# A change to a kernel

A Trainium2 kernel in raw Bass for eight cores. Each change is traced through the code before it is run; then its result is given, and at the end why.

## The inputs

From the reference program:

~~~python
D_MODEL = 1024
BATCH = 1
SEQ = 2048
DEPTH = 1
DN_HEADS = 4
DN_HEAD_DIM = 128
DN_WIDTH = DN_HEADS * DN_HEAD_DIM
CONV_WIDTH = 4
CHUNK = 64
DA_HEADS = 4
DA_QK_DIM = 64
DA_V_DIM = 2 * DA_QK_DIM
DA_WIDTH = DA_HEADS * DA_V_DIM
DA_QK_WIDTH = DA_HEADS * 2 * DA_QK_DIM
LAYER_INDEX = 0
LAMBDA_INIT = 0.8 - 0.6 * math.exp(-0.3 * LAYER_INDEX)
Q_BLOCK = 128
EPS = 1e-6
NEG_INF = -1e30
IN_SPLITS = (3 * DN_WIDTH, DN_WIDTH, DN_HEADS, DN_HEADS,
             DA_QK_WIDTH, DA_QK_WIDTH, DA_WIDTH, DA_WIDTH,
             D_MODEL, D_MODEL)
N_IN = sum(IN_SPLITS)
IN_SPLIT_IDX = [int(i) for i in np.cumsum(IN_SPLITS)[:-1]]
kernel_name = "hybrid_gdn_diffattn_gated_merge"
_drawn_inputs = setup_inputs
def setup_inputs(seed: int = 0) -> dict:
    key = jax.random.key(seed)
    ks = jax.random.split(key, 20)
    nrm = lambda k, shape, s: jax.random.normal(k, shape, jnp.float32) * s
    dt = jnp.exp(jax.random.uniform(ks[5], (DN_HEADS,), jnp.float32,
                                    math.log(1e-3), math.log(1e-1)))
    return {
        "x": nrm(ks[0], (BATCH, SEQ, D_MODEL), 1.0),
        "norm_w": 1.0 + nrm(ks[1], (D_MODEL,), 0.02),
        "w_in": nrm(ks[2], (D_MODEL, N_IN), D_MODEL ** -0.5),
        "conv_w": nrm(ks[3], (CONV_WIDTH, 3 * DN_WIDTH), CONV_WIDTH ** -0.5),
        "a_log": jnp.log(jax.random.uniform(ks[4], (DN_HEADS,), jnp.float32, 1.0, 16.0)),
        "dt_bias": dt + jnp.log(-jnp.expm1(-dt)),
        "dn_norm_w": 1.0 + nrm(ks[6], (DN_HEAD_DIM,), 0.02),
        "q_norm_w": 1.0 + nrm(ks[7], (DA_QK_DIM,), 0.02),
        "k_norm_w": 1.0 + nrm(ks[8], (DA_QK_DIM,), 0.02),
        "lambda_q1": nrm(ks[9], (DA_QK_DIM,), 0.1),
        "lambda_k1": nrm(ks[10], (DA_QK_DIM,), 0.1),
        "lambda_q2": nrm(ks[11], (DA_QK_DIM,), 0.1),
        "lambda_k2": nrm(ks[12], (DA_QK_DIM,), 0.1),
        "da_norm_w": 1.0 + nrm(ks[13], (DA_V_DIM,), 0.02),
        "w_out_a": nrm(ks[14], (DN_WIDTH, D_MODEL), DN_WIDTH ** -0.5),
        "w_out_b": nrm(ks[15], (DA_WIDTH, D_MODEL), DA_WIDTH ** -0.5),
        "w_out": nrm(ks[16], (D_MODEL, D_MODEL), D_MODEL ** -0.5),
    }
def setup_inputs(seed=0):
    import zlib
    import numpy as np
    out = dict(_drawn_inputs(seed))
    spreads = {}
    factors = {'norm_w': 3.575,
     'dn_norm_w': 27.694,
     'q_norm_w': 8.0,
     'k_norm_w': 8.0,
     'lambda_q1': 28.768,
     'lambda_k1': 43.231,
     'lambda_k2': 34.456,
     'da_norm_w': 35.109,
     'lambda_q2': 8.0}
    for name, (base, spread) in spreads.items():
        noise = np.random.default_rng([zlib.crc32(name.encode()), seed]).standard_normal(out[name].shape)
        drawn = base * np.exp(spread * noise) if base else spread * noise
        out[name] = __import__('jax').numpy.asarray(drawn.astype(out[name].dtype))
    for name, factor in factors.items():
        out[name] = (out[name] * factor).astype(out[name].dtype)
    return out
~~~

## The kernel

This version passes the check below. Parts that the changes do not touch are left out, as marked.

~~~python
from contextlib import ExitStack
import numpy as np
import concourse.bass as bass
from concourse import mybir
F32 = mybir.dt.float32
F32R = mybir.dt.float32r
BF16 = mybir.dt.bfloat16
ALU = mybir.AluOpType
ACT = mybir.ActivationFunctionType
AX_X = mybir.AxisListType.X
P = 128
CORES = 8
# ... lines 13 to 20 left out
TT = SEQ // P
OT = OWN // P
NB = 512
TG = SEQ // NB
# ... lines 25 to 43 left out
class Constants:
    MADE = ("ident", "tri_incl", "ident_b")
    def __init__(self, nc, k, ins, ctx):
        self.nc, self.k, self.ins = nc, k, ins
        sem = lambda n: ctx.enter_context(nc.semaphore("const_" + n))
# ... lines 49 to 58 left out
    def pool(self, pool):
# ... lines 60 to 64 left out
        nc.gpsimd.affine_select(out=k.ident[:, :], in_=k.ident[:, :], compare_op=ALU.not_equal, fill=1.0,
                                base=0, pattern=[[-1, P]], channel_multiplier=1).then_inc(s_made, 1)
        nc.gpsimd.affine_select(out=k.tri_incl[:, :], in_=k.tri_incl[:, :], compare_op=ALU.is_ge, fill=0.0,
                                base=0, pattern=[[1, P]], channel_multiplier=-1).then_inc(s_made, 1)
# ... lines 69 to 74 left out
class Stored:
    def __init__(self, nc, ctx):
        sem = lambda n: ctx.enter_context(nc.semaphore("stored_" + n))
        self.norm, self.v, self.convs = ([sem(f"{n}{i}") for i in range(2)] for n in ("keys_queries", "values", "convs"))
        self.rows = [sem(f"rows{i}") for i in range(4)]
# ... lines 80 to 83 left out
class Decay:
    V = ("bias", "neg", "abs", "max0", "one_plus", "g_pos", "g", "b_plus", "beta")
    A = ("exp_a", "exp_abs", "exp_b", "ln", "eg", "erest", "elast")
    def __init__(self, nc, k, ins, ctx, ps):
        self.nc, self.k, self.ins, self.ps = nc, k, ins, ps
        sem = lambda n: ctx.enter_context(nc.semaphore("dc_" + n))
        sb = lambda n, s: ctx.enter_context(nc.sbuf_tensor("dc_" + n, s, F32))
# ... lines 91 to 93 left out
        self.s_ld, self.s_v, self.s_a, self.s_mm, self.s_m = (sem(n) for n in ("loaded", "vector_done", "scalar_done", "summed", "masks"))
# ... lines 95 to 97 left out
    def pool_masks(self, pool):
# ... lines 99 to 102 left out
        nc.gpsimd.affine_select(out=gt[:, :], in_=gt[:, :], compare_op=ALU.is_gt, fill=0.0, base=0,
                                pattern=[[-1, P]], channel_multiplier=1).then_inc(self.s_m, 1)
# ... lines 105 to 150 left out
def pool_pair_mask(nc, k, pool, s_m, room):
# ... lines 152 to 154 left out
    nc.gpsimd.affine_select(out=not_up, in_=not_up, compare_op=ALU.is_gt, fill=NEG, base=0,
                            pattern=[[1, P]], channel_multiplier=-1).then_inc(s_m, 1)
# ... lines 157 to 159 left out
def phase_attn_proj(nc, k, ins, h_hi, h_lo, w_in, q_s, k_s, v_s):
# ... lines 161 to 163 left out
    PIECE = 2
# ... lines 165 to 175 left out
    with ExitStack() as ctx:
        const = Constants(nc, k, ins, ctx)
        sem = lambda n: ctx.enter_context(nc.semaphore("ap_" + n))
        sb = lambda n, s, d=F32: ctx.enter_context(nc.sbuf_tensor("ap_" + n, s, d))
# ... lines 180 to 216 left out
        def _(sp):
            def load_w(cat):
                for j in range(PIECES):
                    rows = slice(j * PIECE, (j + 1) * PIECE)
# ... lines 221 to 264 left out
        def _(pool):
# ... lines 266 to 278 left out
        def _(act):
# ... lines 280 to 344 left out
        def _(dve):
# ... lines 346 to 415 left out
        def _(pe):
            def transpose(n):
                m = order[n]
                pe.wait_ge(s_kn, m + 1)
                if m >= 2:
                    pe.wait_ge(s_lo, m - 1)
                for h in range(HEADS):
                    last = nc.tensor.transpose(psT[:, m % 2, h * P:(h + 1) * P], kn[:, m % 2, h * P:(h + 1) * P], k.ident[:, :])
                last.then_inc(s_tr, 1)
# ... lines 425 to 435 left out
            for n, (cat, t) in enumerate(tiles):
                rows = slice(t * P, (t + 1) * P)
# ... lines 438 to 449 left out
                for c in range(KT):
                    if n == first_of[cat] and c % PIECE == 0:
                        pe.wait_ge(s_wlo, cat * PIECES + c // PIECE + 1)
                    stat = (h_hi[:, c, rows], h_lo[:, c, rows])
# ... lines 454 to 468 left out
def phase_chan_proj(nc, k, h_hi, h_lo, w_in, a_s, qa_s, z_s, g_s):
# ... lines 470 to 501 left out
        for there, group in ((turn.new_weights, tiles), (turn.conv, convs), (turn.conv and (turn.own or turn.tile < HEADS), normed),
                             (not turn.conv, gate_rows), (not turn.own, kv_units), (turn.own, own_units)):
# ... lines 504 to 507 left out
    with ExitStack() as ctx:
        sem = lambda n: ctx.enter_context(nc.semaphore("cp_" + n))
        sb = lambda n, s, d=F32: ctx.enter_context(nc.sbuf_tensor("cp_" + n, s, d))
# ... lines 511 to 519 left out
        s_m = sem("mask_step")
# ... lines 521 to 523 left out
        s_w = k.s_chan
        s_whi, s_wlo, s_mm = sem("w_hi_ready"), sem("w_lo_ready"), sem("projected")
        s_tap3, s_conv, s_silu, s_tr = sem("last_tap"), sem("tap_added"), sem("activated"), sem("transposed")
        s_sq, s_ss, s_ms, s_rs = sem("squared"), sem("summed"), sem("mean_ready"), sem("rnorm_ready")
        s_krs, s_out = sem("key_factor"), sem("out_ready")
        s_tanh, s_row, s_st, s_str = sem("tanh_ready"), sem("gate_ready"), k.s_stored.convs, k.s_stored.rows
        block = ctx.enter_context(nc.Block())
        w_v = w_in.rearrange("(c p) n -> p c n", p=P)
        weights = lambda turn: [t[:, turn.tile % RING] for t in ((own_hi, own_lo) if turn.own else (kv_hi, kv_lo))]
        tile_no = {(t.own, t.tile): p for p, t in enumerate(tiles)}
        def bank(turn, back=0, start=0):
            at = turn.lead - back + start
# ... lines 536 to 541 left out
        def _(sp):
# ... lines 543 to 547 left out
            sp.sem_clear(k.spent)
# ... lines 549 to 551 left out
            for u in range(len(turns) + LAG + 1):
# ... lines 553 to 558 left out
                if done.conv:
                    v = number(convs, done)
                    sp.wait_ge(s_out, v + 1)
                    dst = qa_s[done.tile] if done.own else a_s[done.tile, done.group * NB:(done.group + 1) * NB, :]
                    sp.dma_start(dst.rearrange("(b p) d -> p b d", p=P), out_t[:, v % 2, 0:done.width // P]).then_inc(s_st[v % 2], 16)
                else:
                    r = number(gate_rows, done)
                    sp.wait_ge(s_row, r + 1)
# ... lines 567 to 571 left out
        def _(pool):
            for m, turn in enumerate(normed):
                pool.wait_ge(s_ms, m + 1)
                if m >= 2:
                    pool.wait_ge(s_out, number(convs, normed[m - 2]) + 1)
                b = turn.width // P
                nc.gpsimd.tensor_tensor(rs[:, m % 2, 0:b], ss[:, m % 2, 0:b], k.minus_half[:, 0:b], ALU.pow).then_inc(s_rs, 1)
            pool_pair_mask(nc, k, pool, s_m, mask_room)
        @block.scalar
        def _(act):
# ... lines 582 to 608 left out
            def gate(turn):
# ... lines 610 to 613 left out
                if r < KV:
                    nc.scalar.activation(row[:, r % ROWS], bank(turn), ACT.Silu).then_inc(s_row, 1)
# ... lines 616 to 636 left out
        def _(dve):
# ... lines 638 to 642 left out
            def add_taps(turn):
                v = number(convs, turn)
                dve.wait_ge(s_tap3, v + 1)
                for i in range(HALO):
# ... lines 647 to 650 left out
                    part = acc[:, v % 2, start:turn.width]
                    nc.vector.scalar_tensor_tensor(part, bank(turn, back, start), taps[:, tap_tile(turn), TAPS - 1 - back:TAPS - back],
                                                   part, ALU.mult, ALU.add).then_inc(s_conv, 1)
            def norm_scale(turn):
# ... lines 655 to 658 left out
                nc.vector.tensor_reduce(ss[:, m % 2, 0:b], sq[:, m % 2, 0:turn.width].rearrange("p (b d) -> p b d", d=HEAD), AX_X,
                                        ALU.add).then_inc(s_ss, 1)
                dve.wait_ge(s_ss, m + 1)
                nc.vector.tensor_scalar(ss[:, m % 2, 0:b], ss[:, m % 2, 0:b], EPS, float(HEAD) if turn.own else 1.0,
                                        ALU.add, ALU.mult).then_inc(s_ms, 1)
            def write_out(turn):
# ... lines 665 to 668 left out
                if turn in normed:
# ... lines 670 to 672 left out
                    if not turn.own:
                        factor = key_rs[:, m % 2, 0:b]
                        nc.vector.tensor_tensor(factor, rs[:, m % 2, 0:b], k.sqrt_beta[:, turn.tile, turn.group * b:(turn.group + 1) * b],
                                                ALU.mult).then_inc(s_krs, 1)
# ... lines 677 to 680 left out
                nc.vector.tensor_tensor(out_t[:, v % 2, 0:b], src, factor[:, :, None].to_broadcast([P, b, HEAD]), ALU.mult).then_inc(s_out, 1)
            def gate(turn):
                r = number(gate_rows, turn)
                dve.wait_ge(s_tanh, r - KV + 1)
                nc.vector.tensor_scalar(row[:, r % ROWS], row[:, r % ROWS], 1.0, 0.5, ALU.add, ALU.mult).then_inc(s_row, 1)
# ... lines 686 to 701 left out
        def _(pe):
            def project(turn):
                if turn.new_weights:
                    pe.wait_ge(s_wlo, tile_no[turn.own, turn.tile] + 1)
                if turn.own and turn.no >= OWN_BANKS:
# ... lines 707 to 709 left out
                    elif number(gate_rows, old) < KV:
                        pe.wait_ge(s_row, number(gate_rows, old) + 1)
# ... lines 712 to 726 left out
            def transpose(turn):
                v = number(convs, turn)
                pe.wait_ge(s_silu, v + 1)
                if v >= 2:
                    pe.wait_ge(s_out, v - 1)
                for b in range(turn.width // P):
                    last = nc.tensor.transpose(psT[:, v % 2, b * P:(b + 1) * P], silu[:, v % 2, b * P:(b + 1) * P], k.ident[:, :])
                last.then_inc(s_tr, 1)
# ... lines 735 to 745 left out
def phase_delta(nc, k, ins, a_s, qa_s, z_s, q_s, k_s, v_s):
    Q = NB // P
    PASSES, LAST = TG, TG - 1
    GROUPS = 2
    PER = PASSES // GROUPS
    OWN0 = Q - OT
    STREAMS = range(HEADS)
    PK = HEADS * Q
# ... lines 754 to 764 stand in the diff
    at = lambda t, i: t // Q % PER * PK + i * Q + t % Q
    own = lambda t: t >= TT - OT
    with ExitStack() as ctx:
        sem = lambda n: ctx.enter_context(nc.semaphore("dl_" + n))
        sb = lambda n, s, d=F32: ctx.enter_context(nc.sbuf_tensor("dl_" + n, s, d))
# ... lines 770 to 772 left out
        K, KT_ = sb("K", [P, PASSES, HEADS, Q, P]), sb("KT", [P, PASSES, HEADS, Q, P])
        V = sb("V", [P, PER, HEADS, Q, P])
        early = k.early_loads
# ... lines 776 to 782 stand in the diff
        S, vn = sb("S", [P, HEADS, P]), sb("vn", [P, HEADS, P])
        DI = sb("DI", [P, HEADS, OT, P])
        ss, rr = sb("ss", [P, HEADS, OT]), sb("rr", [P, HEADS, OT])
        quarter = lambda ap, j: ap[:, j * GK // 4:(j + 1) * GK // 4, :].rearrange("p (h c) t -> p h c t", h=HEADS)
        Qt, Qd, Z, AT = (quarter(LT[0], j) for j in range(4))
# ... lines 788 to 792 left out
        psA = [ctx.enter_context(nc.psum_tensor(f"dl_psA{i}", [P, NB], F32)) for i in STREAMS]
        psB = [ctx.enter_context(nc.psum_tensor(f"dl_psB{i}", [P, NB], F32)) for i in STREAMS]
        ps = lambda n: (psB, psA)[n % 2]
        s_w, s_k, s_v = sem("weight_loaded"), [sem(f"k_loaded{n}") for n in range(PASSES)], [sem(f"v_loaded{n}") for n in range(PASSES)]
        s_q = sem("qz_loaded")
        s_zero, s_state, s_neg = sem("zeros_written"), sem("state_zeroed"), sem("neg_decay")
        s_lg0 = sem("log_decay_first_pass")
        s_lg, s_dt, s_d = sem("log_decay"), sem("decay_summed"), sem("decay")
# ... lines 801 to 806 stand in the diff
        s_ks, s_r, s_pv, s_vn, s_ps, s_S = sem("keys_state"), sem("residual"), sem("new_values"), sem("new_values_copied"), sem("state_product"), sem("state_added")
        s_tq, s_qt, s_aqk, s_at, s_o, s_oc = sem("queries_transposed"), sem("queries_copied"), sem("scores"), sem("scores_decayed"), sem("outputs"), sem("outputs_copied")
# ... lines 809 to 811 left out
        rows = lambda ap, n=Q: ap[:, None, :].to_broadcast([P, n, P])
        cols = lambda ap, n=Q: ap[:, :, None].to_broadcast([P, n, P])
        flat = lambda ap: ap.rearrange("p q t -> p (q t)")
        quad = lambda b: slice(b * BLK, (b + 1) * BLK)
        lowest, highest = slice(0, HALF), slice(HALF, P)
# ... lines 817 to 822 stand in the diff
        @block.sync
        def _(sp):
# ... lines 825 to 827 left out
            def load_v(n):
                if n >= PER:
                    sp.wait_ge(s_pv, ((n - PER + 1) * Q) * HEADS)
                for i in STREAMS:
                    sp.dma_start(V[:, n % PER, i], a_s[HEADS + i, n * NB:(n + 1) * NB, :].rearrange("(q p) d -> p q d", p=P)).then_inc(s_v[n], 16)
            stored = k.s_stored
            stored.wait(sp, stored.convs, stored.keys_end)
            load_k(0)
            load_k(1)
            with nc.allow_non_contiguous_dma(reason="one weight per partition, once"):
# ... lines 838 to 843 left out
            stored.wait(sp, stored.rows, stored.rows_end)
            sp.wait_ge(s_y6, PER)
# ... lines 846 to 850 left out
            sp.wait_ge(s_y6, PASSES)
# ... lines 852 to 857 left out
        def _(pool):
            def log_decay(n):
                for i in STREAMS:
                    pool.wait_ge(s_dt, upto(n - 1, i))
                    nc.gpsimd.tensor_tensor(Lg[:, i], rows(gt[:, :]), cols(k.g[:, i, n * Q:(n + 1) * Q]), ALU.mult).then_inc(s_lg, 1)
            def decay_own_keys():
                for i in STREAMS:
                    pool.wait_ge(s_tk, upto(LAST, i))
                    keys = K[:, LAST, i, OWN0:Q]
                    nc.gpsimd.tensor_tensor(keys, keys, cols(k.erest[:, i, TT - OT:TT], OT), ALU.mult).then_inc(s_kd, 1)
            k.s_stored.wait(pool, k.s_stored.convs, k.s_stored.convs_end)
# ... lines 869 to 874 stand in the diff
            log_decay(3)
            for i in STREAMS:
                pool.wait_ge(s_d, upto(LAST, i))
                nc.gpsimd.tensor_tensor(DI[:, i], LT[LAST // PER][:, span(LAST, i), :][:, OWN0:Q, :], rows(k.ident[:, :], OT), ALU.add).then_inc(s_di, 1)
            decay_own_keys()
            pool.wait_ge(s_q, 2 * HEADS * 16)
            for i in STREAMS:
                nc.gpsimd.tensor_tensor(Qd[:, i], Qt[:, i], cols(k.eg[:, i, TT - OT:TT], OT), ALU.mult).then_inc(s_qd, 1)
# ... lines 883 to 885 left out
            for i in STREAMS:
                pool.wait_ge(s_hi, i + 1)
                nc.gpsimd.tensor_tensor(lo[:, i], flat(oz[:, i]), hi[:, i].bitcast(F32), ALU.subtract).then_inc(s_lo, 1)
        @block.scalar
        def _(act):
            def copy(dst, src, scale=1.0):
                return nc.scalar.activation(dst, src, ACT.Copy, scale=scale)
            def prepare(n):
                for i in STREAMS:
                    act.wait_ge(s_dt, upto(n, i))
                    nc.scalar.activation(flat(LT[group(n)][:, span(n, i), :]), ps(n)[i][:, :], ACT.Exp).then_inc(s_d, 1)
                for i in STREAMS:
                    act.wait_ge(s_tk, upto(n, i))
                    copy(KT_[:, n, i].rearrange("p q t -> p (q t)"), ps(n)[i][:, :]).then_inc(s_kt, 1)
            def gather(n):
                act.wait_ge(s_lt, upto(n))
                if n >= PER:
# ... lines 903 to 908 stand in the diff
                copy(T5[quad(1), n % PER, :], a[j][quad(1), :])
                copy(T5[quad(3), n % PER, :], a[j + 1][quad(3), :]).then_inc(s_t5c, 1)
            def level5(n):
                (_, b), j = level_banks(n)
                g = group(n)
                act.wait_ge(s_y5, n + 1)
                copy(X[quad(1), span(n), 0:BLK], tiles32(b[j][quad(1), :]), -1.0)
                copy(Y[g][quad(2), span(n), quad(3)], tiles32(b[j + 1][quad(2), :]), -1.0)
                copy(Y[g][quad(0), span(n), quad(1)], tiles32(b[j][quad(0), :]), -1.0).then_inc(s_y5c, 1)
            def level6_first(n):
                (a, _), j = level_banks(n)
                act.wait_ge(s_t6, n + 1)
                for h in range(2):
                    last = copy(T6[highest, n % PER, h * NB:(h + 1) * NB], a[j + h][highest, :])
                last.then_inc(s_t6c, 1)
            def level6(n):
                (_, b), j = level_banks(n)
                g, k0 = group(n), n % PER * PK
                act.wait_ge(s_y6, n + 1)
                for h in range(2):
# ... lines 929 to 935 stand in the diff
                for i in STREAMS:
                    act.wait_ge(s_pv, t * HEADS + i + 1)
                    copy(vn[:, i], bankV(i), 1.0 if own(t) else k.erest[:, i, t:t + 1]).then_inc(s_vn, 1)
                if own(t):
                    for i in STREAMS:
                        act.wait_ge(s_o, (t - TT + OT) * HEADS + i + 1)
                        copy(oS[:, i, t - TT + OT], bankO(i)).then_inc(s_oc, 1)
                if t == LAST * Q:
                    for i in STREAMS:
                        act.wait_ge(s_tq, i + 1)
                        copy(QT[:, i].rearrange("p j c t -> p (j c t)"), psB[i][:, :]).then_inc(s_qt, 1)
# ... lines 947 to 955 left out
            for t in range(EARLY):
                state(t)
            levels(1)
            for t in range(EARLY, TT):
# ... lines 960 to 963 left out
            for i in STREAMS:
                act.wait_ge(s_oz, i + 1)
                copy(hi[:, i], flat(oz[:, i])).then_inc(s_hi, 1)
        @block.vector
        def _(dve):
            for i in STREAMS:
                nc.vector.tensor_tensor(Lg[:, i], rows(gt[:, :]), cols(k.g[:, i, 0:Q]), ALU.mult).then_inc(s_lg0, 1)
            nc.vector.memset(S[:, :, :], 0.0).then_inc(s_state, 1)
            nc.vector.tensor_scalar(neg_eg[:, :, :], k.eg[:, :, :], -1.0, None, ALU.mult).then_inc(s_neg, 1)
            dve.wait_ge(s_w, 16)
            def products(n):
                for i in STREAMS:
                    dve.wait_ge(s_g, upto(n, i))
                    if n == LAST:
                        dve.wait_ge(s_di, i + 1)
                    lt = flat(LT[group(n)][:, span(n, i), :])
# ... lines 980 to 1006 stand in the diff
                for b in range(2):
                    nc.vector.tensor_copy(X[quad(b), :, quad(b)], Xc[quad(b), :, :]).then_inc(s_place, 1)
                for b in (2, 3, 0, 1):
                    nc.vector.tensor_copy(Y[g][quad(b), :, quad(b)], Yc[quad(b), :, :]).then_inc(s_place, 1)
            def residual(t):
                n, q = t // Q, t % Q
                dve.wait_ge(s_v[n], HEADS * 16)
                for i in STREAMS:
                    dve.wait_ge(s_ks, t * HEADS + i + 1)
                    v = V[:, n % PER, i, q, :]
                    nc.vector.scalar_tensor_tensor(v, bankKS(i), neg_eg[:, i, t:t + 1], v, ALU.mult, ALU.add).then_inc(s_r, 1)
            def state(t):
                for i in STREAMS:
                    dve.wait_ge(s_ps, t * HEADS + i + 1)
                    nc.vector.scalar_tensor_tensor(S[:, i], S[:, i], k.elast[:, i, t:t + 1], bankS(i), ALU.mult, ALU.add).then_inc(s_S, 1)
# ... lines 1022 to 1048 stand in the diff
                if t == LAST * Q + 1:
                    for i in STREAMS:
                        dve.wait_ge(s_aqk, i + 1)
                        nc.vector.tensor_tensor(flat(AT[:, i]), psB[i][:, 0:OWN], flat(DI[:, i]), ALU.mult).then_inc(s_at, 1)
            for i in STREAMS:
                dve.wait_ge(s_sq, i + 1)
                nc.vector.tensor_reduce(ss[:, i], sq[:, i], AX_X, ALU.add).then_inc(s_ss, 1)
                dve.wait_ge(s_ss, i + 1)
                nc.vector.tensor_scalar(ss[:, i], ss[:, i], 1.0 / HEAD, EPS, ALU.mult, ALU.add).then_inc(s_ms, 1)
            for i in STREAMS:
                dve.wait_ge(s_rr, i + 1)
                nc.vector.tensor_tensor(on[:, i], oS[:, i], cols(rr[:, i], OT), ALU.mult).then_inc(s_on, 1)
            for i in STREAMS:
                dve.wait_ge(s_to, i + 1)
                dve.wait_ge(s_q, 2 * HEADS * 16)
                nc.vector.scalar_tensor_tensor(flat(oz[:, i]), psA[i][:, 0:OWN], dnw[:, 0:1], flat(Z[:, i]), ALU.mult, ALU.mult).then_inc(s_oz, 1)
# ... lines 1065 to 1067 left out
        def _(pe):
            def prepare(n):
                for i in STREAMS:
                    if n:
                        pe.wait_ge(s_lg, upto(n - 1, i))
                    else:
                        pe.wait_ge(s_lg0, i + 1)
                    if n >= 2:
                        pe.wait_ge(s_lt, upto(n - 2, i))
# ... lines 1077 to 1080 left out
                for i in STREAMS:
                    pe.wait_ge(s_k[n], HEADS * 16)
                    pe.wait_ge(s_d, upto(n, i))
# ... lines 1084 to 1086 left out
                for i in STREAMS:
                    pe.wait_ge(s_kt, upto(n, i))
                    for q in range(Q):
# ... lines 1090 to 1100 stand in the diff
                    last = nc.tensor.matmul(a[j + 1][quad(3), c], LT[g][quad(2), k0 + m, quad(3)], Xc[quad(2), k0 + m, :], start=True, stop=True)
                last.then_inc(s_t5, 1)
            def level5(n):
# ... lines 1104 to 1111 stand in the diff
                    nc.tensor.matmul(b[j][quad(1), c], y, t, start=True, stop=True)
                    nc.tensor.matmul(b[j + 1][quad(2), c], T5[quad(3), n % PER, c], Yc[quad(3), k0 + m, :], start=True, stop=True)
                    last = nc.tensor.matmul(b[j][quad(0), c], t, y, start=True, stop=True)
                last.then_inc(s_y5, 1)
            def level6_first(n):
                (a, _), j = level_banks(n)
                g, k0 = group(n), n % PER * PK
                pe.wait_ge(s_y5c, n + 1)
                if n % PER == 0:
# ... lines 1121 to 1127 stand in the diff
                g, k0 = group(n), n % PER * PK
                pe.wait_ge(s_t6c, n + 1)
                if n % PER == 0:
                    pe.wait_ge(s_place, 6 * g + 4)
                for m in range(PK):
                    f = slice(m * HALF, (m + 1) * HALF)
                    c = slice(m % (PK // 2) * HALF, (m % (PK // 2) + 1) * HALF)
# ... lines 1135 to 1141 stand in the diff
                n, q = t // Q, t % Q
                g = group(n)
                for i in STREAMS:
# ... lines 1145 to 1149 left out
                for i in STREAMS:
# ... lines 1151 to 1154 left out
                    nc.tensor.matmul(bankV(i), Y[g][:, at(t, i), :], V[:, n % PER, i, q, :], start=True, stop=True).then_inc(s_pv, 1)
# ... lines 1156 to 1168 left out
                if t == LAST * Q:
                    for i in STREAMS:
                        pe.wait_ge(s_qd, i + 1)
                        pe.wait_ge(s_y6c, PASSES)
                        for j, src in enumerate((Qt, Qd)):
                            for c in range(OT):
                                f = (j * OT + c) * P
                                last = nc.tensor.transpose(psB[i][:, f:f + P], src[:, i, c, :], k.ident[:, :])
                        last.then_inc(s_tq, 1)
                if t == LAST * Q + 1:
                    for i in STREAMS:
                        pe.wait_ge(s_qt, i + 1)
                        for c in range(OT):
                            last = nc.tensor.matmul(psB[i][:, c * P:(c + 1) * P], KT_[:, LAST, i, OWN0 + c, :], QT[:, i, 0, c, :], start=True, stop=True)
                        last.then_inc(s_aqk, 1)
            for n in range(PASSES):
                prepare(n)
            levels(0)
            for t in range(EARLY):
                state(t)
            pe.wait_ge(s_S, EARLY * HEADS)
            levels(1)
            for t in range(EARLY, TT):
                state(t)
            for i in STREAMS:
                pe.wait_ge(s_on, i + 1)
                for c in range(OT):
                    last = nc.tensor.transpose(psA[i][:, c * P:(c + 1) * P], on[:, i, c, :], k.ident[:, :])
                last.then_inc(s_to, 1)
class Early:
    HALF_KEYS = SEQ // 2
    def tiles(self, nc, all_phases, ctx):
        sb = lambda n, s, d=F32R: ctx.enter_context(nc.sbuf_tensor("early_" + n, s, d, side="right"))
        with ExitStack() as before:
# ... lines 1203 to 1209 stand in the diff
        self.q, self.q_low = sb("q", [P, HEADS, 2, OWN]), sb("q_low", [P, HEADS, 2, OWN])
        self.bias = sb("bias", [P, SEQ], BF16)
    def semaphores(self, nc, ctx):
        sem = lambda n: ctx.enter_context(nc.semaphore("early_" + n))
        self.s_k = [[sem(f"k{h}_half{x}_loaded") for x in range(2)] for h in range(HEADS)]
        self.s_q, self.s_b, self.s_bias, self.s_v = sem("q_loaded"), sem("bias_loaded"), sem("bias_copied"), [sem("v_loaded0"), sem("v_loaded1")]
    def load_keys(self, sp, k_s, h, tile):
        for x in range(2):
            keys = slice(x * self.HALF_KEYS, (x + 1) * self.HALF_KEYS)
            for part in range(2):
                sp.dma_start(tile[part * QK:(part + 1) * QK, :, keys].bitcast(F32),
                             k_s[part, h][:, keys].rearrange("(c r) t -> r c t", c=2)).then_inc(self.s_k[h][x], 16)
    def load_values(self, sp, v_s, h, tile):
        sp.dma_start(tile, v_s[:, h * HEAD:(h + 1) * HEAD].rearrange("(t p) n -> p t n", p=P)).then_inc(self.s_v[h % 2], 16)
    def load_queries(self, sp, q_s):
        for part, tile in ((0, self.q), (1, self.q_low)):
            for half in range(2):
                for c in range(2):
                    sp.dma_start(tile[half * QK:(half + 1) * QK, :, c, :].bitcast(F32),
                                 q_s[part, :, c * QK:(c + 1) * QK, :].rearrange("h r t -> r h t")).then_inc(self.s_q, 16)
    def load_bias(self, sp, key_bias, bias_in):
        sp.dma_start(bias_in, key_bias.to_broadcast([P, SEQ])).then_inc(self.s_b, 16)
class Ahead:
    RAW, GATES = 8, 4
    ROWS = [(name, j) for name, n in (("w_out_a", WIDTH // P), ("w_out_b", WIDTH // P), ("w_out", D_MODEL // P)) for j in range(n)]
    def __init__(self, nc, ctx):
        sb = lambda n, s, d=F32: ctx.enter_context(nc.sbuf_tensor("ahead_" + n, s, d))
        sem = lambda n: ctx.enter_context(nc.semaphore("ahead_" + n))
        self.rows = sb("rows", [P, self.RAW, D_MODEL])
# ... lines 1239 to 1242 left out
    def load_row(self, sp, ins, j):
        name, row = self.ROWS[j]
        sp.dma_start(self.rows[:, j % self.RAW, :], ins[name][row * P:(row + 1) * P, :]).then_inc(self.s_rows[j % self.RAW], 16)
# ... lines 1246 to 1248 left out
def phase_attention(nc, k, ins, q_s, k_s, v_s, z_s, g_s):
    GB = OT
    STEPS = HEADS * GB
# ... lines 1252 to 1254 left out
    blk = lambda b: TT - OT + b % GB
    chunks = lambda b: blk(b) // 4 + 1
    width = lambda b, c: min(NB, (blk(b) + 1) * P - c * NB)
    cu = lambda b, c: sum(chunks(x) for x in range(b)) + c
    CU = cu(STEPS, 0)
    CHUNKS = [(b, c) for b in range(STEPS) for c in range(chunks(b))]
    GROUPS = STEPS // GB
    S_RING, A_RING, W_RING, O_RING, G_RING = 2, 2, 4, 1, 2
    turns = []
    for b in range(STEPS + LAG):
        n_main, n_tail = (chunks(b) if b < STEPS else 0), (chunks(b - LAG) if b >= LAG else 0)
        for c in range(max(n_main, n_tail)):
            turns.append(dict(main=cu(b, c) if c < n_main else None, tail=cu(b - LAG, c) if c < n_tail else None,
                              step=b, begins=c == 0, ends=c == max(n_main, n_tail) - 1, out=None, group={}))
    for y in range(CU, CU + 10):
        turns.append(dict(main=None, tail=y, step=None, begins=False, ends=False, out=None, group={}))
    due = []
    for turn in turns:
        turn["factor_after_max"], turn["factor_after_combine"] = [], []
        if turn["begins"] and 1 <= turn["step"] <= STEPS:
            due = [(name, turn["step"] - 1) for name in ("fl", "L", "rL", "rc", "F")]
# ... lines 1276 to 1287 left out
    for b in range(STEPS):
# ... lines 1289 to 1298 left out
    with ExitStack() as ctx:
        sem = lambda n: ctx.enter_context(nc.semaphore("at_" + n))
        sb = lambda n, s, d=F32: ctx.enter_context(nc.sbuf_tensor("at_" + n, s, d))
# ... lines 1302 to 1320 left out
        psA = ctx.enter_context(nc.psum_tensor("at_psA", [P, A_RING, 4, P], F32))
# ... lines 1322 to 1334 left out
        def _(sp):
# ... lines 1336 to 1361 left out
        def _(pool):
            nc.gpsimd.memset(negf, 0.0).then_inc(s_cst, 1)
            pool.wait_ge(s_cst, 1)
            nc.gpsimd.affine_select(out=negf, in_=negf, compare_op=ALU.is_ge, fill=NEG, base=0,
                                    pattern=[[-1, P]], channel_multiplier=1).then_inc(s_cst, 1)
# ... lines 1367 to 1392 left out
        def _(act):
# ... lines 1394 to 1435 left out
        def _(dve):
# ... lines 1437 to 1538 left out
        def _(pe):
# ... lines 1540 to 1562 left out
            def transpose(y):
                b, c = CHUNKS[y]
                pe.wait_ge(s_cb, y + 1)
                pe.wait_ge(s_ev, y + 1)
                for j in range(width(b, c) // P):
                    last = nc.tensor.transpose(psA[:, y % A_RING, j, :], E[:, b % EBUF, 0, c * NB + j * P:c * NB + (j + 1) * P], k.ident[:, :])
                last.then_inc(s_tr, 1)
# ... lines 1570 to 1597 left out
def phase_output(nc, k, ins, g_s, out):
# ... lines 1599 to 1608 left out
    with ExitStack() as ctx:
        sem = lambda n: ctx.enter_context(nc.semaphore("out_" + n))
        sb = lambda n, s, d=F32: ctx.enter_context(nc.sbuf_tensor("out_" + n, s, d))
# ... lines 1612 to 1630 left out
        def _(sp):
# ... lines 1632 to 1647 left out
        def _(pool):
# ... lines 1649 to 1659 left out
        def _(act):
# ... lines 1661 to 1672 left out
        def _(dve):
# ... lines 1674 to 1697 left out
        def _(pe):
# ... lines 1699 to 1737 left out
        sb = lambda n, s, d=F32: ctx.enter_context(nc.sbuf_tensor(n, s, d))
# ... lines 1739 to 1755 left out
        sb = lambda n, s, d=F32: masks.enter_context(nc.sbuf_tensor(n, s, d))
# ... lines 1757 to 1796 left out
~~~

## The check

Each version is built for the chip and then run in the instruction-level simulator with its race detector on. The run must end, and the outputs must be finite and agree with the reference within bounds. A version can fail by a data race, a semaphore race, a deadlock, NaN or inf, wrong values, a read of memory that it has not written, or a refusal by the build. The simulator fills memory that was never written with NaN and refuses most reads of bytes that still belong to an earlier tile.

## Change 1, to the kernel above

~~~diff
--- before.py
+++ after.py
@@ -754,11 +754,10 @@
     GK = PER * PK
     BLK = 32
     HALF = P // 2
-    STEPS = BLK - 2
+    SUB = BLK // 2
+    STEPS = SUB - 2
     CHUNKS = range(TT)
     EARLY = PER * Q
-    AT_ONCE = 9
-    SHARE = -(-(STEPS - AT_ONCE) // EARLY)
     upto = lambda n, i=HEADS - 1: n * HEADS + i + 1
     group = lambda n: n // PER
     span = lambda n, i=None: slice(n % PER * PK, (n % PER + 1) * PK) if i is None else slice(n % PER * PK + i * Q, n % PER * PK + (i + 1) * Q)
@@ -776,7 +775,9 @@
         Y0, LT1, X, rows_in, Xc, A, T = early.dl
         LT, Y = [sb("LT0", [P, GK, P]), LT1], [Y0, sb("Y1", [P, GK, P])]
         Yc, T5 = early.dl_levels
-        term = sb("term", [P, BLK * BLK // 4])
+        term = sb("term", [P, 2 * SUB * SUB // 4])
+        T4 = sb("T4", [P, GK, BLK])
+        quad_rows, low_rows = sb("quad_rows", [P, P // BLK]), sb("low_rows", [P, 1])
         Lg = sb("Lg", [P, HEADS, Q, P])
         T6 = Lg[:, :, :, :].rearrange("p h q t -> p (h q t)").rearrange("p (n f) -> p n f", n=PER)
         bias_in = Lg[:, :, :, :].rearrange("p h q t -> p (h q t)")
@@ -801,6 +802,8 @@
         s_tk, s_kt, s_g, s_di, s_lt = sem("keys_transposed"), sem("keys_copied"), sem("products"), sem("decay_kept"), sem("products_decayed")
         s_rows, s_in, s_sub, s_fwd, s_out = sem("rows_gathered"), sem("blocks_in"), sem("blocks_started"), sem("substituted"), sem("blocks_out")
         s_place = sem("blocks_placed")
+        s_blank, s_low = sem("solve_tiles_zeroed"), sem("row_mask")
+        s_t4, s_t4c, s_y4, s_y4c = sem("level4_first"), sem("level4_first_copied"), sem("level4"), sem("level4_added")
         s_t5, s_t5c, s_y5, s_y5c = sem("level5_first"), sem("level5_first_copied"), sem("level5"), sem("level5_copied")
         s_t6, s_t6c, s_y6, s_y6c = sem("level6_first"), sem("level6_first_copied"), sem("level6"), sem("level6_copied")
         s_kd, s_qd = sem("keys_decayed"), sem("queries_decayed")
@@ -817,6 +820,8 @@
         bankKS, bankV, bankS = (lambda i, j=j: psA[i][:, j * P:(j + 1) * P] for j in range(3))
         bankO = lambda i: psB[i][:, 0:P]
         tiles32 = lambda ap: ap.rearrange("p (k t) -> p k t", t=BLK)
+        tiles16 = lambda ap: ap[:, 0:PK * SUB].rearrange("p (k t) -> p k t", t=SUB)
+        blocks16 = lambda ap: ap[:, :, :].rearrange("p i j -> p (i j)").rearrange("p (u r) -> p u r", u=2)[:, :, 0:SUB * BLK].rearrange("p u (i j) -> p u i j", j=BLK)
         tiles64 = lambda ap: ap.rearrange("p (k t) -> p k t", t=HALF)
         def level_banks(n):
             return (psA, psB), 2 * (n % PER)
@@ -869,6 +874,15 @@
             k.s_stored.wait(pool, k.s_stored.rows, k.s_stored.rows_end)
             nc.gpsimd.memset(Y[0][:, :, :], 0.0).then_inc(s_zero, 1)
             log_decay(1)
+            nc.gpsimd.memset(T[:, :, :], 0.0).then_inc(s_blank, 1)
+            nc.gpsimd.memset(T4[:, :, :], 0.0).then_inc(s_blank, 1)
+            nc.gpsimd.memset(quad_rows[:, :], -1.0).then_inc(s_low, 1)
+            pool.wait_ge(s_low, 1)
+            nc.gpsimd.affine_select(out=quad_rows[:, :], in_=quad_rows[:, :], compare_op=ALU.is_ge, fill=0.0, base=-SUB,
+                                    pattern=[[-BLK, P // BLK]], channel_multiplier=1).then_inc(s_low, 1)
+            pool.wait_ge(s_low, 2)
+            nc.gpsimd.affine_select(out=quad_rows[:, :], in_=quad_rows[:, :], compare_op=ALU.is_ge, fill=0.0, base=BLK - 1,
+                                    pattern=[[BLK, P // BLK]], channel_multiplier=-1).then_inc(s_low, 1)
             nc.gpsimd.memset(X[:, :, :], 0.0).then_inc(s_zero, 1)
             nc.gpsimd.memset(Y[1][:, :, :], 0.0).then_inc(s_zero, 1)
             log_decay(2)
@@ -903,6 +917,12 @@
                     act.wait_ge(s_in, group(n))
                 for b in range(P // BLK):
                     copy(rows_in[quad(b), span(n), :], LT[group(n)][quad(b), span(n), quad(b)]).then_inc(s_rows, 1)
+            def level4_first(n):
+                if n == 0:
+                    act.wait_ge(s_blank, 2)
+                    act.wait_ge(s_low, 4)
+                act.wait_ge(s_t4, n + 1)
+                copy(T4[:, span(n), 0:SUB], tiles16(psA[n % PER]), low_rows[:, 0:1]).then_inc(s_t4c, 1)
             def level5_first(n):
                 (a, _), j = level_banks(n)
                 act.wait_ge(s_t5, n + 1)
@@ -929,7 +949,7 @@
                     last = copy(Y[g][lowest, k0 + h * PK // 2:k0 + (h + 1) * PK // 2, highest], tiles64(b[j + h][lowest, :]), -1.0)
                 last.then_inc(s_y6c, 1)
             def levels(g):
-                for step in (level5_first, level5, level6_first, level6):
+                for step in (level4_first, level5_first, level5, level6_first, level6):
                     for n in range(g * PER, (g + 1) * PER):
                         step(n)
             def state(t):
@@ -980,27 +1000,37 @@
                     nc.vector.tensor_tensor(lt, ps(n)[i][:, :], lt, ALU.mult).then_inc(s_lt, 1)
             def blocks_in(g):
                 dve.wait_ge(s_rows, (g + 1) * PER * (P // BLK))
-                nc.vector.transpose(A[:, :, :], rows_in[:, :, :].rearrange("p k i -> p i k")).then_inc(s_in, 1)
+                nc.vector.transpose(A[:, 0:BLK, :], rows_in[:, :, :].rearrange("p k i -> p i k")).then_inc(s_in, 1)
                 dve.wait_ge(s_in, g + 1)
-                nc.vector.tensor_scalar(T[:, :, :], A[:, :, :], -1.0, None, ALU.mult).then_inc(s_sub, 1)
+                dve.wait_ge(s_blank, 1)
+                nc.vector.tensor_scalar(blocks16(T), blocks16(A), -1.0, None, ALU.mult).then_inc(s_sub, 1)
                 dve.wait_ge(s_sub, 2 * g + 1)
                 nc.vector.memset(T[:, :, :].rearrange("p i j -> p (i j)")[:, 0:BLK * BLK:BLK + 1], 1.0).then_inc(s_sub, 1)
                 dve.wait_ge(s_sub, 2 * g + 2)
             def substitute(g, j):
                 before = 2 * (g * STEPS + j - 1)
-                shape = [P, BLK - 1 - j, j]
-                part = term[:, 0:shape[1] * j].rearrange("p (i c) -> p i c", c=j)
+                shape = [P, 2, SUB - 1 - j, j]
+                part = term[:, 0:2 * shape[2] * j].rearrange("p (u i c) -> p u i c", u=2, c=j)
+                a, t = blocks16(A), blocks16(T)
                 dve.wait_ge(s_fwd, before)
-                nc.vector.tensor_tensor(part, A[:, j + 1:BLK, j:j + 1].to_broadcast(shape), T[:, j:j + 1, 0:j].to_broadcast(shape), ALU.mult).then_inc(s_fwd, 1)
+                nc.vector.tensor_tensor(part, a[:, :, j + 1:SUB, j:j + 1].to_broadcast(shape), t[:, :, j:j + 1, 0:j].to_broadcast(shape), ALU.mult).then_inc(s_fwd, 1)
                 dve.wait_ge(s_fwd, before + 1)
-                nc.vector.tensor_tensor(T[:, j + 1:BLK, 0:j], T[:, j + 1:BLK, 0:j], part, ALU.subtract).then_inc(s_fwd, 1)
+                nc.vector.tensor_tensor(t[:, :, j + 1:SUB, 0:j], t[:, :, j + 1:SUB, 0:j], part, ALU.subtract).then_inc(s_fwd, 1)
             def blocks_out(g):
                 dve.wait_ge(s_fwd, 2 * (g + 1) * STEPS)
                 if g:
                     dve.wait_ge(s_y5, PER)
-                nc.vector.transpose(Xc[:, :, :].rearrange("p k j -> p j k"), T[:, :, :].rearrange("p i j -> p j i")).then_inc(s_out, 1)
-                nc.vector.transpose(Yc[:, :, :].rearrange("p k i -> p i k"), T[:, :, :]).then_inc(s_out, 1)
-                dve.wait_ge(s_out, 2 * (g + 1))
+                nc.vector.transpose(Xc[:, :, :].rearrange("p k j -> p j k"), T[:, 0:BLK, :].rearrange("p i j -> p j i")).then_inc(s_out, 1)
+                nc.vector.transpose(Yc[:, :, :].rearrange("p k i -> p i k"), T[:, 0:BLK, :]).then_inc(s_out, 1)
+            def level4(n):
+                dve.wait_ge(s_y4, n + 1)
+                x, y = Xc[:, span(n), 0:SUB], Yc[:, span(n), SUB:BLK]
+                nc.vector.tensor_tensor(x, x, tiles16(psB[2 * (n % PER)]), ALU.add).then_inc(s_y4c, 1)
+                nc.vector.tensor_tensor(y, y, tiles16(psB[2 * (n % PER) + 1]), ALU.add).then_inc(s_y4c, 1)
+            def place(g):
+                for n in range(g * PER, (g + 1) * PER):
+                    level4(n)
+                dve.wait_ge(s_y4c, 2 * PER * (g + 1))
                 dve.wait_ge(s_zero, 2 + g)
                 if g:
                     dve.wait_ge(s_t6, PER)
@@ -1022,27 +1052,24 @@
             products(0)
             products(1)
             blocks_in(0)
+            dve.wait_ge(s_low, 3)
+            nc.vector.tensor_reduce(low_rows[:, :], quad_rows[:, :], AX_X, ALU.add).then_inc(s_low, 1)
             for j in range(1, STEPS + 1):
                 substitute(0, j)
-                if j == 10:
-                    products(2)
-                if j == 20:
-                    products(3)
+            products(2)
             blocks_out(0)
+            products(3)
             dve.wait_ge(s_neg, 1)
             dve.wait_ge(s_state, 1)
+            place(0)
             blocks_in(1)
-            for j in range(1, AT_ONCE + 1):
+            for j in range(1, STEPS + 1):
                 substitute(1, j)
-            j = AT_ONCE + 1
+            blocks_out(1)
             for t in range(EARLY):
                 residual(t)
-                for _ in range(SHARE):
-                    if j <= STEPS:
-                        substitute(1, j)
-                        j += 1
                 state(t)
-            blocks_out(1)
+            place(1)
             for t in range(EARLY, TT):
                 residual(t)
                 state(t)
@@ -1090,11 +1117,31 @@
                         kt = KT_[:, n, i, q, :]
                         last = nc.tensor.matmul(ps(n)[i][:, q * P:(q + 1) * P], kt, kt, start=True, stop=True)
                     last.then_inc(s_g, 1)
+            def level4_first(n):
+                g, k0 = group(n), n % PER * PK
+                pe.wait_ge(s_out, 2 * g + 1)
+                if g == 0:
+                    pe.wait_ge(s_lt, upto(PASSES - 1))
+                for m in range(PK):
+                    for b in range(P // BLK):
+                        last = nc.tensor.matmul(tiles16(psA[n % PER])[quad(b), m, :], LT[g][quad(b), k0 + m, quad(b)], Xc[quad(b), k0 + m, 0:SUB], start=True, stop=True)
+                last.then_inc(s_t4, 1)
+            def level4(n):
+                g, k0 = group(n), n % PER * PK
+                x, y = tiles16(psB[2 * (n % PER)]), tiles16(psB[2 * (n % PER) + 1])
+                pe.wait_ge(s_out, 2 * g + 2)
+                pe.wait_ge(s_t4c, n + 1)
+                for m in range(PK):
+                    for b in range(P // BLK):
+                        nc.tensor.matmul(x[quad(b), m, :], Yc[quad(b), k0 + m, :], T4[quad(b), k0 + m, 0:SUB], start=True, stop=True)
+                    for b in range(P // BLK):
+                        last = nc.tensor.matmul(y[quad(b), m, :], T4[quad(b), k0 + m, :], Yc[quad(b), k0 + m, SUB:BLK], start=True, stop=True)
+                last.then_inc(s_y4, 1)
             def level5_first(n):
                 (a, _), j = level_banks(n)
                 g, k0 = group(n), n % PER * PK
                 if n % PER == 0:
-                    pe.wait_ge(s_out, 2 * g + 1)
+                    pe.wait_ge(s_y4c, 2 * PER * (g + 1))
                 for m in range(PK):
                     c = slice(m * BLK, (m + 1) * BLK)
                     nc.tensor.matmul(a[j][quad(1), c], LT[g][quad(0), k0 + m, quad(1)], Xc[quad(0), k0 + m, :], start=True, stop=True)
@@ -1104,8 +1151,6 @@
                 (_, b), j = level_banks(n)
                 g, k0 = group(n), n % PER * PK
                 pe.wait_ge(s_t5c, n + 1)
-                if n % PER == 0:
-                    pe.wait_ge(s_out, 2 * g + 2)
                 for m in range(PK):
                     c = slice(m * BLK, (m + 1) * BLK)
                     t, y = T5[quad(1), n % PER, c], Yc[quad(1), k0 + m, :]
@@ -1121,7 +1166,7 @@
                     pe.wait_ge(s_place, 6 * g + 2)
                 for m in range(PK):
                     c = slice(m % (PK // 2) * HALF, (m % (PK // 2) + 1) * HALF)
-                    last = nc.tensor.matmul(a[j + 2 * m // PK][highest, c], LT[g][lowest, k0 + m, highest], X[lowest, k0 + m, :], start=True, stop=True)
+                    last = nc.tensor.matmul(a[j + 2 * m // PK][:, c], LT[g][:, k0 + m, :], X[:, k0 + m, :], start=True, stop=True)
                 last.then_inc(s_t6, 1)
             def level6(n):
                 (_, b), j = level_banks(n)
@@ -1135,7 +1180,7 @@
                     last = nc.tensor.matmul(b[j + 2 * m // PK][lowest, c], T6[highest, n % PER, f], Y[g][highest, k0 + m, highest], start=True, stop=True)
                 last.then_inc(s_y6, 1)
             def levels(g):
-                for step in (level5_first, level5, level6_first, level6):
+                for step in (level4_first, level4, level5_first, level5, level6_first, level6):
                     for n in range(g * PER, (g + 1) * PER):
                         step(n)
             def state(t):
@@ -1203,7 +1248,7 @@
             dl = lambda n, s: before.enter_context(nc.sbuf_tensor("dl_" + n, s, F32, side="right"))
             gk, blk = 2 * HEADS * TT // 4, 32
             self.dl_levels = dl("Yc", [P, gk, blk]), dl("T5", [P, 2, gk * blk // 2])
-            self.dl = dl("Y0", [P, gk, P]), dl("LT1", [P, gk, P]), dl("X", [P, gk, P // 2]),                 *(dl(n, [P, gk, blk]) for n in ("rows", "Xc", "A", "T"))
+            self.dl = dl("Y0", [P, gk, P]), dl("LT1", [P, gk, P]), dl("X", [P, gk, P // 2]),                 *(dl(n, [P, gk + extra, blk]) for n, extra in (("rows", 0), ("Xc", 0), ("A", 1), ("T", 1)))
         self.o_delta = all_phases.enter_context(nc.sbuf_tensor("early_o_delta", [P, HEADS, 2, OWN], F32R, side="right"))
         self.keys = [sb("keys0", [P, 2, SEQ]), sb("keys1", [P, 2, SEQ])]
         self.values = sb("values", [P, TT, HEAD], F32)
~~~

### Trace

1. The hunks in order.
 - Constants: `SUB = 16`, `STEPS = 14`; `AT_ONCE` and `SHARE` go.
 - Tiles: `term` becomes [P, 128]; new `T4` [P, 32, 32], `quad_rows` [P, 4], `low_rows` [P, 1].
 - Semaphores: new `s_blank`, `s_low`, `s_t4`, `s_t4c`, `s_y4`, `s_y4c`.
 - Views: `tiles16` takes the first 256 columns of a bank; `blocks16` views A and T.
 - Pool: memsets of T and T4, and a row mask.
 - Scalar: `level4_first` copies psA to T4.
 - Vector: `blocks_in`, `substitute`, `blocks_out`, new `level4` and `place`, new main order.
 - PE: `level4_first` and `level4`; level 5 waits on `s_y4c`; `level6_first` uses all 128 partitions.
 - Early: A and T grow to [P, 33, 32].

2. Sizes: OWN = 256, OT = 2, TT = 16, Q = 4, HEADS = 4, PK = 16, PER = 2, GK = 32. A and T hold 33*32 = 1056 elements per partition. On the left, T4 adds 4096 B, term gives back 512 B, and the small tiles add little. The left total includes unprinted tiles, so no sum can be formed. On the right, the printed dl tiles take 64 KiB + 256 B against 68 KiB for the early tiles, so that side gains no total.

3. Pool mask. The first `affine_select` keeps -1 where p - 32b - 16 >= 0; the second keeps it where 31 + 32b - p >= 0. Waits at 1 and 2 separate the three Pool instructions. Vector waits `s_low` 3, reduces four columns with three zeros, and increments to 4. low_rows is -1 where p % 32 >= 16, else 0. Scalar waits `act.wait_ge(s_low, 4)`. The mask is right and ordered.

4. `blocks16` by hand. Split 1056 as (u r) with u = 2: r = 528 = 16*33. Keep r in 0..511 and split it into i = 16, j = 32. For u = 0 the flat indices are 0..511, rows 0..15. For u = 1 they are 528 + 32i + j. First row, i = 0: 528..559, which is row 16 columns 16..31 and then row 17 columns 0..15. Middle, i = 7: 752..783, row 23 columns 16..31 and row 24 columns 0..15. Last, i = 15: 1008..1039, row 31 columns 16..31 and row 32 columns 0..15. All are below 1056, so nothing leaves the tile.

5. Who writes A row 32? The one printed write is `nc.vector.transpose(A[:, 0:BLK, :], ...)`, rows 0..31, flat 0..1023. The `s_blank` memsets cover T and T4, not A. Next, `nc.vector.tensor_scalar(blocks16(T), blocks16(A), -1.0, ...)` reads the complete view, j = 0..31, including flat 1024..1039. Those 16 floats exist only because of `("A", 1)`, and no printed line fills them under the name A. The waits order the transpose and T's memset; neither supplies these bytes. They hold either NaN or an earlier tile's data. This occurs in `blocks_in(0)` on every schedule.

6. Could the substitution be the only full-width reader, making that row harmless? `substitute` indexes `a[:, :, j + 1:SUB, j:j + 1]`, columns below 16, and stays inside. The `tensor_scalar` has no column slice, so the read in step 5 does happen. Its result goes to T row 32, which `blocks_out` excludes by `T[:, 0:BLK, :]`. The final numbers would not show this NaN, but the read itself is unsupported.

7. The same wrap inside valid rows: T rows 17..31, columns 0..15, receive -A. The Pool memset zeroed these earlier, and Vector's write comes after `dve.wait_ge(s_blank, 1)`. Row 16 columns 0..15 (flat 512..527) are skipped and remain 0. The substitution writes only columns below 15 of each diagonal half, so T21 holds J = -L21 except for its first row.

8. Effect on level 4. `level4_first` forms L @ Xc[:, 0:16], so T4's lower half is -(L21 T11 + L22 J). `level4` forms T22 times that and adds it to Xc, which already contains J. With T22 L22 = I - T22, the sum is J - T22 L21 T11 - J + T22 J = -T22 L21 T11 + T22 J. The desired lower-left block is -T22 L21 T11. The extra T22 J is not zero for a general L21. The Yc addition carries the same term. This would be a finite numerical fault after the bad read.

9. Substitution extents: j = 1 uses 2*14*1 = 28 elements; j = 7 uses 2*8*7 = 112; j = 14 uses 2*1*14 = 28. Term's 128 suffices. The waits at `before` and `before + 1` order each pair. `blocks_out` expects 28(g + 1), matching 14 steps of two increments.

10. PSUM for group 0: `level4_first` writes psA[0] and psA[1] after `pe.wait_ge(s_lt, upto(PASSES - 1))`, so all four products passes have been read out of psA and psB. For group 1, `pe.wait_ge(s_S, EARLY * HEADS)` precedes `levels(1)`, and every s_S follows the state's bank reads. Each output is 16 fp32 columns in its own quadrant with row and column tile equal to b, and the 16 slots fill 256 columns. Different row tiles write different quadrants, so this is not the same-quadrant collision the Trainium skill's PSUM page warns of.

11. Liveness of `place(0)`: it needs s_y4 from PE and s_t4c from Scalar. Vector issues products(2), blocks_out(0) and products(3) before it, which supply s_out and s_lt. Scalar's order between prepare and levels is left out. For group 1, blocks_out(1) waits for `s_y5` 2, reached in `levels(0)`. The early states use Y0, and place(1) waits for new s_y4c counts after them. No printed cycle appears.

12. `level6_first` now contracts all partitions. X rows 64..127 come from the Pool memset; `place` and scalar level 5 write only quads 0 and 1. Finite LT rows times zero add nothing. The added lower output partitions of psA held data that s_y5c shows is finished with. T4 columns 16..31 are also zero from the memset before `act.wait_ge(s_blank, 2)`.

13. Ranking: the A row 32 read is certain and earliest, in the first `blocks_in`. The T21 residue is also certain and would give wrong finite values if that read went unnoticed. The left space total remains an unseen build risk. The forecast is a refused or unwritten read in A, with wrong values as the next candidate.

Verdict before the run: it reads memory that it has not written, or goes out of bounds (chance of passing: 4 in 100).

### Result

The version read memory that it had not written, or went out of bounds.

~~~text
RuntimeError: Attempt to read data for sbuf tensor dl_A (id: 62) accessed memory that's potentially conflicting with
  - cp_kv_hi (line 510, 
~~~

## Trying a fix

Step 5 found it: `dl_A` is the SBUF name of A, and the cut message shows the unwritten row 32 still holding bytes of `cp_kv_hi`. The `tensor_scalar` must stop at column `SUB`, which also removes the residue of steps 7 and 8.

~~~diff
--- before.py
+++ after.py
@@ -1004,5 +1004,5 @@
                 dve.wait_ge(s_in, g + 1)
                 dve.wait_ge(s_blank, 1)
-                nc.vector.tensor_scalar(blocks16(T), blocks16(A), -1.0, None, ALU.mult).then_inc(s_sub, 1)
+                nc.vector.tensor_scalar(blocks16(T)[:, :, :, 0:SUB], blocks16(A)[:, :, :, 0:SUB], -1.0, None, ALU.mult).then_inc(s_sub, 1)
                 dve.wait_ge(s_sub, 2 * g + 1)
                 nc.vector.memset(T[:, :, :].rearrange("p i j -> p (i j)")[:, 0:BLK * BLK:BLK + 1], 1.0).then_inc(s_sub, 1)
~~~

The last element read becomes 528 + 480 + 15 = 1023, inside the rows that the transpose wrote. The off-diagonal halves of T stay zero from the Pool memset in both groups, so level 4 adds exactly -T22 L21 T11. No count or size changes, and the run shows that the tiles were allocated. What remains is a race or wait cycle in the reordered Vector work that this early stop hid; the printed waits show none, so a pass is likely. Chance of passing: 83 in 100.

The patched version stopped with an error in the simulator.

~~~text
RuntimeError: Attempt to update semaphore #181 out_y_lo_ready but uncleared and last updated by cp_gate_ready
~~~

### A second try, on top of the first

The first fault is gone; the run reaches the output phase and meets one that it hid. The message says that semaphore 181 is updated as `out_y_lo_ready` although last updated as `cp_gate_ready` and never cleared. Nothing printed clears it: `sp.sem_clear(k.spent)` runs before the `cp_` counts. Later phases likely draw numbers in rotation, and the change adds six in `phase_delta`: `s_blank`, `s_low`, `s_t4`, `s_t4c`, `s_y4`, `s_y4c`. The output phase then likely runs past the cleared numbers. The repair is to give six back. One semaphore can carry the mask and level 4 in stages: 6 counts, then 2 + 2 + 2 + 4 = 10 per group. `s_sub`, incremented on Vector alone, joins `s_fwd`. The net addition is zero, without touching the clearing code.

~~~diff
--- before.py
+++ after.py
@@ -801,8 +801,7 @@
         s_lg, s_dt, s_d = sem("log_decay"), sem("decay_summed"), sem("decay")
         s_tk, s_kt, s_g, s_di, s_lt = sem("keys_transposed"), sem("keys_copied"), sem("products"), sem("decay_kept"), sem("products_decayed")
-        s_rows, s_in, s_sub, s_fwd, s_out = sem("rows_gathered"), sem("blocks_in"), sem("blocks_started"), sem("substituted"), sem("blocks_out")
+        s_rows, s_in, s_fwd, s_out = sem("rows_gathered"), sem("blocks_in"), sem("substituted"), sem("blocks_out")
         s_place = sem("blocks_placed")
-        s_blank, s_low = sem("solve_tiles_zeroed"), sem("row_mask")
-        s_t4, s_t4c, s_y4, s_y4c = sem("level4_first"), sem("level4_first_copied"), sem("level4"), sem("level4_added")
+        s_t4 = sem("level4")
         s_t5, s_t5c, s_y5, s_y5c = sem("level5_first"), sem("level5_first_copied"), sem("level5"), sem("level5_copied")
         s_t6, s_t6c, s_y6, s_y6c = sem("level6_first"), sem("level6_first_copied"), sem("level6"), sem("level6_copied")
@@ -875,13 +874,13 @@
             nc.gpsimd.memset(Y[0][:, :, :], 0.0).then_inc(s_zero, 1)
             log_decay(1)
-            nc.gpsimd.memset(T[:, :, :], 0.0).then_inc(s_blank, 1)
-            nc.gpsimd.memset(T4[:, :, :], 0.0).then_inc(s_blank, 1)
-            nc.gpsimd.memset(quad_rows[:, :], -1.0).then_inc(s_low, 1)
-            pool.wait_ge(s_low, 1)
+            nc.gpsimd.memset(T[:, :, :], 0.0).then_inc(s_t4, 1)
+            nc.gpsimd.memset(T4[:, :, :], 0.0).then_inc(s_t4, 1)
+            nc.gpsimd.memset(quad_rows[:, :], -1.0).then_inc(s_t4, 1)
+            pool.wait_ge(s_t4, 3)
             nc.gpsimd.affine_select(out=quad_rows[:, :], in_=quad_rows[:, :], compare_op=ALU.is_ge, fill=0.0, base=-SUB,
-                                    pattern=[[-BLK, P // BLK]], channel_multiplier=1).then_inc(s_low, 1)
-            pool.wait_ge(s_low, 2)
+                                    pattern=[[-BLK, P // BLK]], channel_multiplier=1).then_inc(s_t4, 1)
+            pool.wait_ge(s_t4, 4)
             nc.gpsimd.affine_select(out=quad_rows[:, :], in_=quad_rows[:, :], compare_op=ALU.is_ge, fill=0.0, base=BLK - 1,
-                                    pattern=[[BLK, P // BLK]], channel_multiplier=-1).then_inc(s_low, 1)
+                                    pattern=[[BLK, P // BLK]], channel_multiplier=-1).then_inc(s_t4, 1)
             nc.gpsimd.memset(X[:, :, :], 0.0).then_inc(s_zero, 1)
             nc.gpsimd.memset(Y[1][:, :, :], 0.0).then_inc(s_zero, 1)
@@ -919,9 +918,7 @@
                     copy(rows_in[quad(b), span(n), :], LT[group(n)][quad(b), span(n), quad(b)]).then_inc(s_rows, 1)
             def level4_first(n):
-                if n == 0:
-                    act.wait_ge(s_blank, 2)
-                    act.wait_ge(s_low, 4)
-                act.wait_ge(s_t4, n + 1)
-                copy(T4[:, span(n), 0:SUB], tiles16(psA[n % PER]), low_rows[:, 0:1]).then_inc(s_t4c, 1)
+                if n % PER == 0:
+                    act.wait_ge(s_t4, 8 + 10 * group(n))
+                copy(T4[:, span(n), 0:SUB], tiles16(psA[n % PER]), low_rows[:, 0:1]).then_inc(s_t4, 1)
             def level5_first(n):
                 (a, _), j = level_banks(n)
@@ -1003,11 +1000,10 @@
                 nc.vector.transpose(A[:, 0:BLK, :], rows_in[:, :, :].rearrange("p k i -> p i k")).then_inc(s_in, 1)
                 dve.wait_ge(s_in, g + 1)
-                dve.wait_ge(s_blank, 1)
-                nc.vector.tensor_scalar(blocks16(T)[:, :, :, 0:SUB], blocks16(A)[:, :, :, 0:SUB], -1.0, None, ALU.mult).then_inc(s_sub, 1)
-                dve.wait_ge(s_sub, 2 * g + 1)
-                nc.vector.memset(T[:, :, :].rearrange("p i j -> p (i j)")[:, 0:BLK * BLK:BLK + 1], 1.0).then_inc(s_sub, 1)
-                dve.wait_ge(s_sub, 2 * g + 2)
+                dve.wait_ge(s_t4, 1)
+                nc.vector.tensor_scalar(blocks16(T)[:, :, :, 0:SUB], blocks16(A)[:, :, :, 0:SUB], -1.0, None, ALU.mult).then_inc(s_fwd, 1)
+                dve.wait_ge(s_fwd, 2 * g * (STEPS + 1) + 1)
+                nc.vector.memset(T[:, :, :].rearrange("p i j -> p (i j)")[:, 0:BLK * BLK:BLK + 1], 1.0).then_inc(s_fwd, 1)
             def substitute(g, j):
-                before = 2 * (g * STEPS + j - 1)
+                before = 2 * (g * (STEPS + 1) + j)
                 shape = [P, 2, SUB - 1 - j, j]
                 part = term[:, 0:2 * shape[2] * j].rearrange("p (u i c) -> p u i c", u=2, c=j)
@@ -1018,5 +1014,5 @@
                 nc.vector.tensor_tensor(t[:, :, j + 1:SUB, 0:j], t[:, :, j + 1:SUB, 0:j], part, ALU.subtract).then_inc(s_fwd, 1)
             def blocks_out(g):
-                dve.wait_ge(s_fwd, 2 * (g + 1) * STEPS)
+                dve.wait_ge(s_fwd, 2 * (g + 1) * (STEPS + 1))
                 if g:
                     dve.wait_ge(s_y5, PER)
@@ -1024,12 +1020,13 @@
                 nc.vector.transpose(Yc[:, :, :].rearrange("p k i -> p i k"), T[:, 0:BLK, :]).then_inc(s_out, 1)
             def level4(n):
-                dve.wait_ge(s_y4, n + 1)
+                if n % PER == 0:
+                    dve.wait_ge(s_t4, 12 + 10 * group(n))
                 x, y = Xc[:, span(n), 0:SUB], Yc[:, span(n), SUB:BLK]
-                nc.vector.tensor_tensor(x, x, tiles16(psB[2 * (n % PER)]), ALU.add).then_inc(s_y4c, 1)
-                nc.vector.tensor_tensor(y, y, tiles16(psB[2 * (n % PER) + 1]), ALU.add).then_inc(s_y4c, 1)
+                nc.vector.tensor_tensor(x, x, tiles16(psB[2 * (n % PER)]), ALU.add).then_inc(s_t4, 1)
+                nc.vector.tensor_tensor(y, y, tiles16(psB[2 * (n % PER) + 1]), ALU.add).then_inc(s_t4, 1)
             def place(g):
                 for n in range(g * PER, (g + 1) * PER):
                     level4(n)
-                dve.wait_ge(s_y4c, 2 * PER * (g + 1))
+                dve.wait_ge(s_t4, 16 + 10 * g)
                 dve.wait_ge(s_zero, 2 + g)
                 if g:
@@ -1053,6 +1050,6 @@
             products(1)
             blocks_in(0)
-            dve.wait_ge(s_low, 3)
-            nc.vector.tensor_reduce(low_rows[:, :], quad_rows[:, :], AX_X, ALU.add).then_inc(s_low, 1)
+            dve.wait_ge(s_t4, 5)
+            nc.vector.tensor_reduce(low_rows[:, :], quad_rows[:, :], AX_X, ALU.add).then_inc(s_t4, 1)
             for j in range(1, STEPS + 1):
                 substitute(0, j)
@@ -1121,4 +1118,6 @@
                 g, k0 = group(n), n % PER * PK
                 pe.wait_ge(s_out, 2 * g + 1)
+                if n % PER == 0:
+                    pe.wait_ge(s_t4, 6 + 10 * g)
                 if g == 0:
                     pe.wait_ge(s_lt, upto(PASSES - 1))
@@ -1131,5 +1130,6 @@
                 x, y = tiles16(psB[2 * (n % PER)]), tiles16(psB[2 * (n % PER) + 1])
                 pe.wait_ge(s_out, 2 * g + 2)
-                pe.wait_ge(s_t4c, n + 1)
+                if n % PER == 0:
+                    pe.wait_ge(s_t4, 10 + 10 * g)
                 for m in range(PK):
                     for b in range(P // BLK):
@@ -1137,10 +1137,10 @@
                     for b in range(P // BLK):
                         last = nc.tensor.matmul(y[quad(b), m, :], T4[quad(b), k0 + m, :], Yc[quad(b), k0 + m, SUB:BLK], start=True, stop=True)
-                last.then_inc(s_y4, 1)
+                last.then_inc(s_t4, 1)
             def level5_first(n):
                 (a, _), j = level_banks(n)
                 g, k0 = group(n), n % PER * PK
                 if n % PER == 0:
-                    pe.wait_ge(s_y4c, 2 * PER * (g + 1))
+                    pe.wait_ge(s_t4, 16 + 10 * g)
                 for m in range(PK):
                     c = slice(m * BLK, (m + 1) * BLK)
~~~

`phase_delta` returns to its former number of semaphores, so the later phases should get their former numbers. Each stage of `s_t4` starts after a wait for the full previous count: 6, 8, 10, 12, 16, then 18, 20, 22, 26. `s_fwd` ends its groups at 30 and 60. The risks are an unprinted use of `s_sub`, an ordering slip in the shared counts, or a wrong value that the early stop hid. The engines' orders admit these stages without a cycle. Chance of passing: 84 in 100.

The patched version passed the check.

The pass confirms that the narrowed `tensor_scalar` and the returned semaphores together are enough; the patched version was not run on a chip. It cures both faults but gives up overlap: PE in `level4`, Scalar and Vector each wait for both passes of the level-4 stage before. No run tested the merge of `s_sub` alone. The rotation of numbers, the range that `k.spent` covers, and that its clear comes before every `cp_` count were guesses at left-out lines. Clearing the `cp_` semaphores before their numbers are reused would be another place to mend.

## Why change 1 failed

Two rules decide the case. The check refuses most reads of bytes that still belong to an earlier tile, and such a read through a view may take only bytes that were written. Before the change, the transpose filled all 32 rows of A and the `tensor_scalar` read exactly those.

The second rule comes from the second message: a semaphore number that an earlier phase has left incremented must be cleared before a later phase increments it under another name. Before the change no such reuse stopped the run. The first try did not touch semaphores, so the six added ones had this fault from the start, hidden by the earlier stop. With the net addition at zero the run passes, which bears out the count as the trigger, though not the exact order in which numbers are given out.

On a chip the stray 16 values reach only T row 32, which `blocks_out` leaves out. The same missing slice also writes -A into T rows 17..31, columns 0..15, and `level4` adds its product on top of that residue. By the code's arithmetic a chip would compute wrong values (not run).

The trace in hindsight. The forecast was right about the first failure. Step 5 decided it, and the message settles that step's "NaN or an earlier tile's data" as the earlier tile.

Recounts agree: 1056, 528, 1039, 28/112/28, and 64 KiB + 256 B against 68 KiB.

The fault in steps 7 and 8 is real in the algebra, since T22 J remains; the column slice in the patched version keeps T21 at the memset's zero. Step 2's left-side total and step 11's order on Scalar rested on left-out lines; the runs show that the tiles fit and that the patched order ends. Step 1 lists six new semaphores, but no step asks which numbers they take from later phases, or whether those numbers were cleared. That was the second failure.

To carry over. When a padded tile is viewed as offset diagonal blocks by reshaping, compute the first and last flat index of the full view, and check that every element an instruction reads through it was written, and that every element it writes through it belongs to the block; padding keeps the view in bounds but fills nothing. When a phase adds semaphores, check also that every number a later phase takes was cleared after its last use.
